# A change to a kernel

A Trainium2 kernel in raw Bass. Each change is traced through the code before it is run; then its result is given, and at the end why.

## The inputs

From the reference program:

~~~python
D_MODEL = 1024
BATCH = 1
SEQ = 256
DEPTH = 1
MIX_WIDTH = D_MODEL
CONV_WIDTH = MIX_WIDTH // 2
FFT_WIDTH = MIX_WIDTH - CONV_WIDTH
GROUP_DIM = 64
CONV_HEADS = CONV_WIDTH // GROUP_DIM
FFT_GROUPS = FFT_WIDTH // GROUP_DIM
IN_PROJ_WIDTH = 3 * CONV_WIDTH + FFT_WIDTH
CONV_K = 3
MEM_LEN = 256
XATTN_HEADS = 4
XATTN_HEAD_DIM = D_MODEL // XATTN_HEADS
N_EXPERTS = 32
TOP_K = 4
D_EXPERT = D_MODEL
SWIGLU_LIMIT = 7.0
SWIGLU_ALPHA = 1.702
ROW_BLOCK = 128
EPS = 1e-5
DEPTH_2 = 4
N_MIXERS = 3
ROPE_THETA = 500000.0
EPS_2 = 1e-6
Q_BLOCK = 128
MASK_VALUE = -1e30
A_HEADS = 8
A_HEAD_DIM = D_MODEL // A_HEADS // 2
A_V_DIM = 2 * A_HEAD_DIM
A_ROT = A_HEAD_DIM // 4
B_HEADS = 16
B_Q_RANK = 384
B_KV_RANK = 256
B_NOPE = 64
B_ROPE = 32
B_V = 64
C_GROUPS = ((128, 1), (512, 4), (2048, 16))
C_HEADS = 16
C_HEAD_DIM = 64
C_ROT = C_HEAD_DIM // 4
C_BLOCK = 64
FFN_DIM = -(-8 * D_MODEL // (3 * 256)) * 256
N_A = (DEPTH_2 + 2) // 3
N_B = (DEPTH_2 + 1) // 3
N_C = DEPTH_2 // 3
def setup_inputs(seed=0):
    out = dict(first_inputs(seed))
    for name, value in second_inputs(seed + 1).items():
        if name != "x":
            out[name + "_2"] = value
    return out
def setup_inputs(seed=0):
    import zlib
    import numpy as np
    out = dict(_drawn_inputs(seed))
    spreads = {}
    factors = {'norm_xattn': 8.0,
     'b_gate_up': 3.304,
     'b_down': 2.682,
     'final_norm_2': 2.829,
     'a_lambda_q2_2': 3.265,
     'a_subln_2': 3.262,
     'b_q_norm_2': 8.0,
     'b_kv_norm_2': 8.0}
    for name, (base, spread) in spreads.items():
        noise = np.random.default_rng([zlib.crc32(name.encode()), seed]).standard_normal(out[name].shape)
        drawn = base * np.exp(spread * noise) if base else spread * noise
        out[name] = jnp.asarray(drawn.astype(out[name].dtype))
    for name, factor in factors.items():
        out[name] = (out[name] * factor).astype(out[name].dtype)
    return out
~~~

## The kernel

This version passes the check below. Parts that the changes do not touch are left out, as marked.

~~~python
import math
import numpy as np
import concourse.bass as bass
from concourse import mybir
from contextlib import ExitStack
F32 = mybir.dt.float32
F32R = mybir.dt.float32r
I32 = mybir.dt.int32
ALU = mybir.AluOpType
ACT = mybir.ActivationFunctionType
AX = mybir.AxisListType
D = 1024
# ... lines 13 to 18 left out
GROUP = 64
E = 32
TOP = 4
CAP = 64
LEVELS = S // CAP
ITEMS = E + 16
FB = 22
EPS1, EPS2 = 1e-5, 1e-6
LIMIT, ALPHA = 7.0, 1.702
R = 4
SR = 2
UW = 2048
MSLOTS = 12
MASKED = -1e30
CONST = {}
def const_table():
    cols = []
    def put(name, a):
        a = np.asarray(a, np.float64).reshape(P, -1)
        CONST[name] = (sum(c.shape[1] for c in cols), a.shape[1])
        cols.append(a)
    put("ones", np.ones((P, P)))
    put("ident", np.eye(P))
    put("before", np.triu(np.ones((P, P)), 1))
    put("slot", np.tile(np.arange(CAP), (P, 2)))
# ... lines 44 to 51 stand in the diff
    near = np.abs(q - k) <= 64
    for name, ok in (("mask0", near), ("mask1", (q - k) % 4 == 0), ("mask2", (q - k) % 16 == 0)):
        m = np.where(ok, 0.0, MASKED * 8.0)
        put(name, m.reshape(NT, P, S).transpose(1, 0, 2) if name == "mask0" else m[0:P])
    return np.concatenate(cols, 1).astype(np.float32)
def dft_table():
    t = np.arange(S)
    ang = 2 * np.pi * ((t[:, None] * t[None, :]) % S) / S
    cs = np.concatenate([np.cos(ang), np.sin(ang)], 1) / math.sqrt(S)
    seq = cs.reshape(NT, P, 2 * S).transpose(1, 0, 2).reshape(P, -1)
    c = np.arange(GROUP)
    ang = 2 * np.pi * ((c[:, None] * c[None, :]) % GROUP) / GROUP
    two = np.eye(P // GROUP)
    own = [np.kron(two, f) / math.sqrt(GROUP) for f in (np.cos(ang), -np.sin(ang))]
    return np.concatenate([seq, *own], 1).astype(np.float32)
def rotation(head, at, r):
    m = np.zeros((head, head))
    for i in range(r):
# ... lines 70 to 82 stand in the diff
DFT = dft_table()
PARAM_SIZES = [
    ("norm_mix", 8), ("norm_mem", 8), ("norm_xattn", 8), ("norm_ffn", 8), ("norm_final", 8),
    ("g_conv", 4), ("g_fft", 4), ("conv_w", 12), ("attn", 32), ("ffn", 32), ("final2", 8),
    ("q_norm", 3), ("kv_norm", 2), ("subln", 2), ("b_router", 64), ("lam", 8 * 64),
]
PARAM = {}
_at = 0
for _n, _w in PARAM_SIZES:
    PARAM[_n] = _at
    _at += _w
NPARAM = _at
PRE = {"w_in": 0, "w_k": 8, "w_v": 12, "w_out": 16, "w_q": 20, "w_o": 24}
N_PRE = 28
POST = {}
_at = 0
LAYER_UNITS = {"a_qkv": 12, "a_o": 4, "b_a": 3, "b_q": 6, "b_k": 4, "b_v": 4, "b_o": 4, "c_qkv": 36, "c_o": 4}
LAYERS = [["a_qkv", "a_o"], ["b_a", "b_q", "b_k", "b_v", "b_o"], ["c_qkv", "c_o"], ["a_qkv", "a_o"]]
FFN_UNITS = FB + FB // 2
for _l, _names in enumerate(LAYERS):
    for _n in _names:
        POST[_n, _l] = _at
        _at += LAYER_UNITS[_n]
    POST["ffn", _l] = _at
    _at += FFN_UNITS
N_POST = _at
def program(nc, x, mem, consts, dft, params, pre, post, router, bgu, bdown, wgu, wdn, out):
    ctx = ExitStack()
    with ctx:
        def sb(name, shape, dt=F32):
            return ctx.enter_context(nc.sbuf_tensor(name, shape, dt))
        def sem(name):
            return ctx.enter_context(nc.semaphore(name))
# ... lines 116 to 141 left out
        bank = [ctx.enter_context(nc.psum_tensor(f"bank{b}", [P, 512], F32)) for b in range(8)]
        def c(name):
            a, n = CONST[name]
            return con[:, a:a + n]
        def g(name, k=0):
            return par[:, PARAM[name] + k:PARAM[name] + k + 1]
        def blocks(a, w=S):
            return a.rearrange("p (b n) -> p b n", n=w)
        def f32(a):
            return a.bitcast(F32)
        def area(at, n):
            return big[:, at * 256:(at + n) * 256]
        ones, ident = c("ones"), c("ident")
        s_x, s_mem, s_const = sem("x_loaded"), sem("mem_loaded"), sem("const_loaded")
        s_eps = sem("eps_set")
        pre_in = [sem(f"pre_in{i}") for i in range(R)]
        pre_done, pre_hi, pre_lo = sem("pre_unit_done"), sem("pre_unit_rounded"), sem("pre_unit_split")
        moe_in = [sem(f"moe_in{i}") for i in range(MSLOTS)]
        moe_used = sem("moe_unit_used")
        post_in = [sem(f"post_in{i}") for i in range(R)]
        post_done, post_hi, post_lo = sem("post_unit_done"), sem("post_unit_rounded"), sem("post_unit_split")
        s_nhi, s_nlo = sem("norm_rounded"), sem("norm_split")
        s_osp = sem("att_out_rounded")
        s_evac = sem("tile_evacuated")
        s_xadd = sem("residual_added")
        s_sq, s_sum, s_root, s_rstd, s_norm = (sem(n) for n in ("norm_squared", "norm_summed", "norm_root", "norm_rstd", "norm_ready"))
        s_hhi, s_hlo, s_hsq, s_hss, s_hsum, s_hroot, s_hrstd = (sem("hand_" + n) for n in ("rounded", "split", "squared", "reduced", "summed", "root", "rstd"))
        s_fg, s_full, s_fb = sem("ffn_gate_scaled"), sem("ffn_hidden"), sem("ffn_bank_done")
# ... lines 170 to 175 stand in the diff
        s_sig = sem("ffn_sigmoid")
        s_out = sem("out_written")
        block = ctx.enter_context(nc.Block())
        class Phase:
            def __init__(self, arrived, hi, lo, done, n):
                self.arrived, self.hi, self.lo, self.done, self.n = arrived, hi, lo, done, n
                self.width = {}
            def cols(self, u):
                return self.width.get(u, UW)
        PRE_PH = Phase(pre_in, pre_hi, pre_lo, pre_done, N_PRE)
        POST_PH = Phase(post_in, post_hi, post_lo, post_done, N_POST)
        for l_, names_ in enumerate(LAYERS):
            for n_ in names_:
                kc_ = {"b_q": 3, "b_k": 2, "b_v": 2}.get(n_, KB)
                for u_ in range(LAYER_UNITS[n_]):
                    POST_PH.width[POST[n_, l_] + u_] = kc_ * 256
        def split_act(act, ph, u, i=0, per=0):
            if u >= ph.n:
                return
            w = ph.cols(u)
            act.wait_ge(ph.arrived[u % R], 16 * (u // R + 1) + i * (16 * per // R))
# ... lines 197 to 218 left out
        def add_norm(name, src, dst, gain, n, eps, src_wait, dst_wait):
# ... lines 220 to 222 left out
            if isinstance(dst, tuple):
                dst, lo = dst
            split_base = sum(len(j["src"]) for j in NORMS if j["lo"] is not None)
            NORMS.append(dict(name=name, src=src, dst=dst, lo=lo, split_base=split_base, gain=gain, n=n, eps=eps, src_wait=src_wait, dst_wait=dst_wait, hands=hands))
            return len(NORMS) - 1
        def norm_ready(eng, j, k=None):
            n = len(NORMS[j]["src"]) if k is None else k + 1
            if NORMS[j]["lo"] is not None:
# ... lines 231 to 233 left out
        def norm_act(act, j):
# ... lines 235 to 239 left out
            if m["hands"]:
                act.wait_ge(s_hss, m["hands"])
# ... lines 242 to 248 left out
            if m["lo"] is not None:
# ... lines 250 to 262 left out
        def norm_dve(dve, j):
# ... lines 264 to 266 left out
            split = m["lo"] is not None
# ... lines 268 to 272 left out
            for k, a in enumerate(m["src"]):
                m["src_wait"](dve, k)
                dve.scalar_tensor_tensor(out[k], a, g(m["gain"][0], m["gain"][1] + k), rstd[:, :], ALU.mult, ALU.mult).then_inc(s_norm, 1)
# ... lines 276 to 279 left out
        class Link:
            n = 0
            def __call__(self, ins, dve):
                ins.then_inc(s_link, 1)
                self.n += 1
                dve.wait_ge(s_link, self.n)
# ... lines 286 to 297 left out
        def project_first(pe, ph, u, t, kind, src, hand):
# ... lines 299 to 302 left out
            for k in range(KB):
                xh, xl = src[k]
                pe.wait_ge(s_hhi, KB * hand.j + k + 1)
                for h in range(2):
                    cs = slice(h * P, (h + 1) * P)
                    oh = o[:, h * S:(h + 1) * S]
                    first = k == 0 and h == 0
                    if kind == "T":
                        pe.matmul(oh, wh[:, k, cs], xh, start=first, stop=False, skip_group_check=True)
                        pe.matmul(oh, wl[:, k, cs], xh, start=False, stop=False, skip_group_check=True)
                    else:
                        pe.matmul(oh, xh[:, cs], wh[:, k, :], start=first, stop=False, skip_group_check=True)
                        pe.matmul(oh, xh[:, cs], wl[:, k, :], start=False, stop=False, skip_group_check=True)
                pe.wait_ge(s_hlo, KB * hand.j + k + 1)
                for h in range(2):
                    cs = slice(h * P, (h + 1) * P)
                    oh = o[:, h * S:(h + 1) * S]
                    if kind == "T":
# ... lines 321 to 324 left out
        def project(pe, ph, u, t, kind, src, kc=KB, i=0, per=0, tper=None, between=None):
            wait_unit(pe, ph, u, i, per)
            tile_free(pe, t, i, per if tper is None else tper)
            wh, wl = (w_[:, u % SR, 0:kc * 256].rearrange("p (k n) -> p k n", k=kc) for w_ in (w_hi, w_lo))
            o = tile_bank(t)
            for h in range(2):
                if h and between is not None:
                    between(pe)
                if kind == "T":
# ... lines 334 to 337 left out
        class Hand:
            def __init__(self, gain, eps, ready, free=None, src=None):
# ... lines 340 to 343 left out
                self.splits = sum(len(m["src"]) for m in NORMS if m["lo"] is not None)
# ... lines 345 to 350 left out
            def square(self, act, i):
                if i == 0:
# ... lines 353 to 356 left out
                    if self.j:
                        act.wait_ge(s_hss, self.j)
                act.activation(sq[:, 2 * i:2 * i + 2, :], self.src[:, 2 * i:2 * i + 2, :], ACT.Square).then_inc(s_hsq, 1)
            def lo(self, dve, i):
                self.ready(dve, i)
                for k in (2 * i, 2 * i + 1):
                    dve.wait_ge(s_hhi, KB * self.j + k + 1)
                    dve.scalar_tensor_tensor(hl[:, k, :], self.src[:, k, :], g(self.gain[0], self.gain[1] + k), f32(ht[:, k, :]), ALU.mult, ALU.subtract).then_inc(s_hlo, 1)
            def reduce(self, dve):
# ... lines 366 to 368 left out
                dve.tensor_reduce(ssq[:, :], sq.rearrange("p k n -> p n k"), AX.X, ALU.add).then_inc(s_hss, 1)
            def total(self, pe):
                pe.wait_ge(s_hss, self.j + 1)
# ... lines 372 to 402 left out
                    h.lo(dve, i)
            stage(act=act_, dve=dve_)
        def tile_done(eng, ph, u, i=0, per=0):
            eng.wait_ge(ph.done, u + 1 + i * per)
        his = [ht[:, k, :] for k in range(KB)]
        los = [hl[:, k, :] for k in range(KB)]
        hts = list(zip(his, los))
        xts = [xt[:, k, :] for k in range(KB)]
        z = [area(k, 1) for k in range(12)]
        u_tok = area(12, 4).rearrange("p (t n) -> p t n", t=NT)
        pq = area(16, 8).rearrange("p (b n) -> p b n", n=2 * S)
        yf = [area(24 + k, 1) for k in range(CB)]
        yc = [area(28 + k, 1) for k in range(CB)]
        cv = big[:, 32 * 256:32 * 256 + CB * (S + 2)].rearrange("p (b n) -> p b n", n=S + 2)
        dft_s = area(64, 5)
        dft_seq = dft_s[:, 0:1024].rearrange("p (t n) -> p t n", t=NT)
        mt = [area(40 + k, 1) for k in range(KB)]
        kx = [area(48 + k, 1) for k in range(KB)]
        vx = area(56, 8).rearrange("p (t n) -> p t n", t=NT)
        qx = [area(64 + k, 1) for k in range(KB)]
        memt = blocks(area(40, 8))
# ... lines 424 to 429 stand in the diff
            return [(a[0][:, k, :], a[1][:, k, :]) for k in range(KB)]
        xadds = [0]
        STAGES = []
        def stage(pe=None, act=None, dve=None, sp=None):
            STAGES.append(dict(pe=pe, act=act, dve=dve, sp=sp))
        def loads(ph, dram, u0, n, width=UW):
            def run(sp):
                for u in range(u0, u0 + n):
                    if u >= R:
                        sp.wait_ge(ph.lo, u - R + 1)
                    sp.dma_start(ring[:, u % R, 0:width], dram[u, :, 0:width]).then_inc(ph.arrived[u % R], 16)
            return run
        def splits_act(ph, u0, n):
            def run(act):
                for u in range(u0, u0 + n):
                    split_act(act, ph, u + SR)
            return run
        def copy_stage(name, ph, dram, u0, kinds, src, src_ready, dests, kc=KB, hand=None):
            n = len(kinds)
            t0 = add_tiles(name, n)
            def pe_(pe):
                if hand is None:
                    src_ready(pe)
                for i in range(n):
                    if hand is not None and i == 0:
                        project_first(pe, ph, u0, t0, kinds[0], src, hand)
                    else:
                        project(pe, ph, u0 + i, t0 + i, kinds[i], src, kc, between=hand.total if hand is not None and i == 1 else None)
            def act_(act):
                for i in range(n):
                    split_act(act, ph, u0 + i + SR)
                    if hand is not None and i == 0:
                        hand.root(act)
            def dve_(dve):
                if hand is not None:
                    hand.reduce(dve)
                for i in range(n):
                    split_dve(dve, ph, u0 + i + SR)
                    if hand is not None and i == 0:
# ... lines 469 to 471 left out
                    if scale[0] is None:
                        dve.tensor_copy(dests[i], tb[:, :].rearrange("p (a n) -> p a n", a=2)).then_inc(s_evac, 1)
                    elif kinds[i] == "T":
                        dve.tensor_tensor(dests[i], tb[:, :].rearrange("p (a n) -> p a n", a=2), rows2, ALU.mult).then_inc(s_evac, 1)
                    else:
                        dve.tensor_scalar(dests[i][:, 0, :], tb[:, 0:S], column(0), None, ALU.mult)
                        dve.tensor_scalar(dests[i][:, 1, :], tb[:, S:2 * S], column(1), None, ALU.mult).then_inc(s_evac, 1)
            scale = [hand or (True if src_ready == "scaled" else None)]
            if src_ready == "scaled":
                src_ready = none
            stage(pe=pe_, dve=dve_, act=act_, sp=loads(ph, dram, u0, n, kc * 256))
            return t0 + n
        def resid_stage(name, ph, dram, u0, src, src_ready, gain=None, eps=None):
# ... lines 485 to 488 left out
            def pe_(pe):
                src_ready(pe)
                for i in range(4):
                    project(pe, ph, u0 + i, t0 + i, "T", src)
# ... lines 493 to 524 left out
        def none(*a):
# ... lines 526 to 528 left out
        def attention(name, heads, groups, twins, q, k, v, pv_parts, o_dst, scale, ready, masks=None, coef=None, o_free=None):
# ... lines 530 to 604 left out
            def maxes(dve, h):
# ... lines 606 to 622 left out
                dve.tensor_scalar(sm[:, m:m + 2 * twins], sm[:, m:m + 2 * twins], -scale, None, ALU.mult).then_inc(s_max, 1)
# ... lines 624 to 634 left out
            def norms(dve, h):
# ... lines 636 to 638 left out
                if twins == 2:
                    link(dve.tensor_scalar(sm[:, r + 2:r + 4], sm[:, r + 2:r + 4], coef, None, ALU.mult), dve)
                    for t in range(NT):
                        ins = dve.tensor_scalar(pr(h, 1)[:, t, :], pr(h, 1)[:, t, :], sm[:, r + 2 + t:r + 3 + t], None, ALU.mult)
                    link(ins, dve)
                    for t in range(NT):
                        ins = dve.scalar_tensor_tensor(pr(h)[:, t, :], pr(h)[:, t, :], sm[:, r + t:r + t + 1], pr(h, 1)[:, t, :], ALU.mult, ALU.add)
                else:
                    for t in range(NT):
                        ins = dve.tensor_scalar(pr(h)[:, t, :], pr(h)[:, t, :], sm[:, r + t:r + t + 1], None, ALU.mult)
# ... lines 649 to 656 left out
            def outs(dve, n):
                if o_free is not None and n == 0:
# ... lines 659 to 665 left out
                if isinstance(o_dst(n), tuple):
# ... lines 667 to 672 left out
                    dve.tensor_copy(o_dst(n), src).then_inc(s_o, 1)
            def dve_(dve):
                maxes(dve, 0)
                for h in range(heads):
                    if h + 1 < heads:
                        maxes(dve, h + 1)
                    norms(dve, h)
                    if h >= 1:
                        if not pairs:
                            outs(dve, h - 1)
                        elif h % 2 == 0:
                            outs(dve, h // 2 - 1)
                outs(dve, heads // 2 - 1 if pairs else heads - 1)
            def act_(act):
                exps(act, 0)
                for h in range(heads):
                    if h + 1 < heads:
                        exps(act, h + 1)
                    turned(act, h)
            stage(pe=pe_, act=act_, dve=dve_)
# ... lines 693 to 698 stand in the diff
            r0 = rope_count[0]
# ... lines 700 to 705 stand in the diff
                return sum(1 for x_ in spec[:l] if x_[1])
            turned_at = [l for l in range(n) if spec[l][1]]
            def wait_two_before(eng, l, i):
                a = index(l)
                if a >= 2:
                    eng.wait_ge(s_evac, t0 + turned_at[a - 2] + 1 + i * n)
                elif r0 or times > 1 or t0:
                    eng.wait_ge(s_evac, t0 + i * n)
            def place(l, i):
                kind, turned_, at, _ = spec[l]
                if kind == "T":
                    a = big[:, at * 256:at * 256 + 512] if isinstance(i, int) else big[:, bass.ds(i * (step * 256) + at * 256, 512)]
                    return a.rearrange("p (a n) -> p a n", a=2)
                m, o = at
                if isinstance(i, int):
                    a = big[:, m * 256:m * 256 + 2048]
                else:
# ... lines 723 to 728 stand in the diff
                pe.matmul(bank[1 + r % 2][:, :], R_, raw[:, r % 2, :], start=True, stop=True).then_inc(s_rot, 1)
            def body_pe(pe, i):
                for l in range(n):
                    if hand is not None and isinstance(i, int) and l == 0:
                        project_first(pe, ph, u0, t0, spec[0][0], src, hand)
                        continue
                    project(pe, ph, u0 + l, t0 + l, spec[l][0], src, kc, i, n, between=hand.total if hand is not None and isinstance(i, int) and l == 1 else None)
                    if l >= 1 and spec[l - 1][1]:
                        rot_one(pe, l - 1, i)
                if spec[n - 1][1]:
                    rot_one(pe, n - 1, i)
            def body_act(act, i):
                for l in range(n):
                    split_act(act, ph, u0 + l + SR, i, n)
                    if hand is not None and isinstance(i, int) and l == 1:
                        hand.root(act)
                    if l not in turned_at:
                        continue
                    r = r0 + index(l)
# ... lines 748 to 758 stand in the diff
                    if not (first and l == 1):
                        split_dve(dve, ph, u0 + l + SR, i, n)
                    if first and l == 0:
# ... lines 762 to 769 stand in the diff
                            dve.tensor_copy(place(l, i), b2).then_inc(s_evac, 1)
                        else:
                            dve.tensor_scalar(place(l, i)[:, 0, :], tb[:, 0:S], column(0), None, ALU.mult)
                            dve.tensor_scalar(place(l, i)[:, 1, :], tb[:, S:2 * S], column(1), None, ALU.mult).then_inc(s_evac, 1)
                        continue
                    r = r0 + index(l)
# ... lines 776 to 783 stand in the diff
            def pe_(pe):
                if hand is None:
                    src_ready(pe)
                body_pe(pe, 0)
                if times > 1:
                    with pe.Fori(1, times) as i:
                        body_pe(pe, i)
            def act_(act):
                body_act(act, 0)
                if times > 1:
                    with act.Fori(1, times) as i:
                        body_act(act, i)
            def dve_(dve):
                base = link.n
                body_dve(dve, 0, base, 0)
                if times > 1:
                    with dve.Fori(1, times) as i:
                        body_dve(dve, i, base, i * per_r)
                link.n = base + per_r * times
            def sp_(sp):
                if times == 1:
                    return loads(ph, dram, u0, n, kc * 256)(sp)
                with sp.Fori(0, times) as i:
# ... lines 807 to 811 left out
            return t0 + n * times
# ... lines 813 to 818 left out
        def ffn_stage(l, hand, gain, eps):
            u0 = POST["ffn", l]
# ... lines 821 to 834 left out
            def out_unit(pe, j, i=0):
                u = ou(j)
                last = j == FB // 2 - 1
                wait_unit(pe, POST_PH, u, i, UP)
# ... lines 839 to 851 left out
            def step_pe(pe, j, i=0):
                for u, q, o in in_order(j):
                    if o is not None:
                        out_unit(pe, o, i)
                    elif q == 0:
                        project_first(pe, POST_PH, u, t0, "T", hts, hand)
                    else:
                        project(pe, POST_PH, u, t0 + q, "T", hts, KB, i, UP, TP, between=hand.total if q == 1 else None)
            def each(eng, step):
                for j in (0, 1):
                    step(eng, j, 0)
                with eng.Fori(0, LOOPS) as i:
                    for j in range(2, 2 + JL):
                        step(eng, j, i)
                step(eng, FB // 2 - 1, 0)
# ... lines 867 to 879 left out
            def step_act(act, j, i):
                if j == 0:
                    split_act(act, POST_PH, gu(0) + SR)
                    hand.root(act)
                    split_act(act, POST_PH, gu(1) + SR)
# ... lines 885 to 889 left out
                for u, q, o in in_order(j):
                    if o is None:
                        sigmoid(act, q, i)
                    split_act(act, POST_PH, u + SR, i, UP)
                    if o is None:
                        round_hidden(act, q, i)
            def act_(act):
# ... lines 897 to 900 left out
                split_act(act, POST_PH, ou(FB // 2 - 1) + SR)
# ... lines 902 to 904 left out
            def scale_gate(dve, q, i):
# ... lines 906 to 909 left out
                dve.tensor_tensor(gsc[:, q % 2, :], tb[:, 0:S], rows, ALU.mult).then_inc(s_fg, 1)
                dve.wait_ge(s_fg, g0 + q + 1 + i * TP)
                dve.tensor_tensor(gup[:, q % 2, :], gsc[:, q % 2, :], tb[:, S:2 * S], ALU.mult)
            def hidden(dve, q, i, base):
                k = base + q + i * TP
                dve.wait_ge(s_sig, g0 + q + 1 + i * TP)
                dve.tensor_tensor(sr2[:, q % 2, :], sgm[:, q % 2, :], rows, ALU.mult).then_inc(s_link, 1)
                dve.wait_ge(s_link, k + 1)
                if g0 + q >= 2:
                    dve.wait_ge(s_hid, g0 + q - 1 + i * TP)
                dve.tensor_tensor(full[:, q % 2, :], gup[:, q % 2, :], sr2[:, q % 2, :], ALU.mult).then_inc(s_full, 1)
# ... lines 921 to 925 left out
            def step_dve(dve, j, i, base):
                if j == 0:
                    hand.reduce(dve)
                    split_dve(dve, POST_PH, gu(0) + SR)
# ... lines 930 to 933 left out
                    split_dve(dve, POST_PH, gu(1) + SR)
# ... lines 935 to 938 left out
                for u, q, o in in_order(j):
                    if o is None:
# ... lines 941 to 945 left out
                    split_dve(dve, POST_PH, u + SR, i, UP)
            def dve_(dve):
# ... lines 948 to 950 left out
                if not out_hand:
                    split_dve(dve, POST_PH, ou(FB // 2 - 1) + SR)
# ... lines 953 to 961 left out
                if out_hand:
                    out_hand.lo(dve, 3)
                    split_dve(dve, POST_PH, ou(FB // 2 - 1) + SR)
            def sp_(sp):
                loads(POST_PH, post, u0, 5)(sp)
                with sp.Fori(0, LOOPS) as i:
                    for n_ in range(UP):
                        u = u0 + 5 + n_
                        sp.wait_ge(post_lo, u - R + 1 + i * UP)
                        sp.dma_start(ring[:, u % R, :], post[bass.ds(i * UP + u, 1), :, :].rearrange("a p n -> (a p) n")).then_inc(post_in[u % R], 16)
                loads(POST_PH, post, u0 + 29, 4)(sp)
# ... lines 973 to 992 left out
        s_lam, s_lame, s_lamn = sem("lambda_sums"), sem("lambda_exps"), sem("lambda_ready")
        INIT = [0.8 - 0.6 * math.exp(-0.3 * i) for i in (0, 3)]
        def lam_dve(dve):
            a = PARAM["lam"]
            for n in range(4):
                lo = a + n * 128
                link(dve.tensor_tensor(lamw[:, :], par[:, lo:lo + 64], par[:, lo + 64:lo + 128], ALU.mult), dve)
# ... lines 1000 to 1003 left out
            for l in range(2):
                link(dve.tensor_tensor(lam_neg[:, l:l + 1], lam_e[:, 5 + 2 * l:6 + 2 * l], lam_e[:, 4 + 2 * l:5 + 2 * l], ALU.subtract), dve)
                dve.tensor_scalar(lam_neg[:, l:l + 1], lam_neg[:, l:l + 1], -INIT[l], None, ALU.add).then_inc(s_lamn, 1)
                dve.tensor_scalar(sub_g[:, l:l + 1], g("subln", l), 1.0 - INIT[l], None, ALU.mult).then_inc(s_lamn, 1)
# ... lines 1008 to 1024 left out
        dests = [blocks(area(2 * i, 2)) for i in range(6)] + [u_tok[:, :, 0:256], u_tok[:, :, 256:512]]
        t_in = copy_stage("w_in", PRE_PH, pre, PRE["w_in"], "TTTTTTNN", hts, none, dests, hand=h_mix)
        s_conv = sem("conv_ready")
# ... lines 1028 to 1045 left out
        def conv_dve(dve):
# ... lines 1047 to 1049 left out
            link(dve.tensor_tensor(cv[:, :, 1:S + 1], blocks(area(4, 4)), blocks(area(8, 4)), ALU.mult), dve)
            for b in range(CB):
                dve.tensor_scalar(yc[b], cv[:, b, 0:S], g("conv_w", b), None, ALU.mult)
            for w in (1, 2):
                link(dve.memset(small[:, 60:61], 0.0), dve)
                for b in range(CB):
                    dve.scalar_tensor_tensor(yc[b], cv[:, b, w:w + S], g("conv_w", 4 * w + b), yc[b], ALU.mult, ALU.add)
            link(dve.memset(small[:, 60:61], 0.0), dve)
            dve.tensor_tensor(blocks(area(28, 4)), blocks(area(28, 4)), blocks(area(0, 4)), ALU.mult).then_inc(s_conv, 1)
# ... lines 1059 to 1061 left out
        copy_stage("w_k", PRE_PH, pre, PRE["w_k"], "TTTT", hts, none, [blocks(area(48 + 2 * i, 2)) for i in range(4)], hand=h_mem)
        copy_stage("w_v", PRE_PH, pre, PRE["w_v"], "NNNN", hts, "scaled", [vx[:, :, i * 256:(i + 1) * 256] for i in range(4)])
        ys_ = rounded("mix", 0, 8)
        n_conv = norm_stage("conv", yc, ([a for a, _ in ys_[0:4]], [b for _, b in ys_[0:4]]), ("g_conv", 0), HALF, eps1, lambda eng, k: eng.wait_ge(s_conv, 1), lambda dve: dve.wait_ge(s_fpq, CB))
        n_fft = norm_stage("fft", yf, ([a for a, _ in ys_[4:8]], [b for _, b in ys_[4:8]]), ("g_fft", 0), HALF, eps1, lambda eng, k: eng.wait_ge(s_fpe, CB + k + 1), none)
        h_xa = resid_stage("w_out", PRE_PH, pre, PRE["w_out"], ys_, lambda pe: norm_ready(pe, n_fft), ("norm_xattn", 0), eps1)
        t_q = copy_stage("w_q", PRE_PH, pre, PRE["w_q"], "TTTT", hts, none, [blocks(area(64 + 2 * i, 2)) for i in range(4)], hand=h_xa)
# ... lines 1069 to 1073 left out
        t = resid_stage("w_o", PRE_PH, pre, PRE["w_o"], hts, lambda pe, o_n=o_n: pe.wait_ge(s_o, o_n))
        n_ffn = norm_stage("moe", xts, [area(56 + k, 1) for k in range(KB)], ("norm_ffn", 0), D, eps1, after_tiles(t), none)
# ... lines 1076 to 1087 left out
        pos_l, gate_l = (big[:, at:at + 256].rearrange("p (t l n) -> p t l n", t=NT, l=LEVELS) for at in (POS, GATE))
# ... lines 1089 to 1104 left out
        slots += [nc.alloc_sbuf_tensor_at(f"moe_w{k}", [P, UW], F32, offset=ht_at + UNIT * at)[:, :] for k, at in enumerate((3, 5, 4, 6, 0, 1, 2))]
        slots += [area(8, 8)]
        fours = [sem(n) for n in ("moe_const", "turned_tokens", "tokens_copied", "logits", "logit_max", "logit_exp", "gate_step", "positions", "item_list", "items_ready")]
        s_mc, s_ht, s_h2, s_lg, s_lm, s_le, s_gt, s_ps, s_il, s_items = fours
        (m_sel, m_gath, m_xg, m_bias, m_gue, m_th, m_g, m_u, m_sig, m_gs, m_h, m_ys, m_tsel, m_selt, m_scat, m_add, m_tab) = (
            sem("moe_" + n) for n in ("selected", "gathered", "rows_copied", "own_bias", "gate_up_copied", "gate_up_turned", "gate_cut", "up_cut",
                                      "sigmoid", "gate_times_sigmoid", "hidden", "result_copied", "selection_turned", "selection_copied",
                                      "scattered", "added", "table_loaded"))
        s_gtp, s_gtc, s_bd, s_bda = sem("gates_turned"), sem("gates_copied"), sem("down_bias_done"), sem("down_bias_added")
        s_big = sem("residual_after_moe")
# ... lines 1115 to 1282 left out
        def moe_dve(dve):
# ... lines 1284 to 1297 left out
            for t_ in range(NT):
                dve.tensor_scalar(st_[:, 4 + t_:5 + t_], top8[:, t_, 0:1], -1.0, None, ALU.mult).then_inc(s_lm, 1) if t_ else \
                    dve.tensor_scalar(st_[:, 4 + t_:5 + t_], top8[:, t_, 0:1], -1.0, None, ALU.mult)
# ... lines 1301 to 1309 left out
            ins = dve.tensor_scalar(st_[:, 0:2], st_[:, 0:2], -1.0, float(TOP), ALU.mult, ALU.add)
# ... lines 1311 to 1315 left out
            for t_ in range(NT):
                ins = dve.scalar_tensor_tensor(tmp[:, t_, :], eqs[cur][:, t_, 16:48], st_[:, t_:t_ + 1], equal[:, t_, :], ALU.is_le, ALU.mult)
# ... lines 1318 to 1323 left out
            link(dve.tensor_tensor(gates, gates, chosen, ALU.mult), dve)
            link(dve.tensor_reduce(st_[:, 8:10], gates, AX.X, ALU.add), dve)
            link(dve.reciprocal(st_[:, 10:12], st_[:, 8:10]), dve)
            for t_ in range(NT):
                ins = dve.tensor_scalar(gates[:, t_, :], gates[:, t_, :], st_[:, 10 + t_:11 + t_], None, ALU.mult)
# ... lines 1329 to 1332 left out
            link(dve.tensor_tensor(tmp, tmp, chosen, ALU.mult), dve)
# ... lines 1334 to 1340 left out
            dve.tensor_scalar(over[0:NC, 8:24], c("slot")[0:NC, 0:16], over[0:NC, 4:5], over[0:NC, 0:1], ALU.is_equal, ALU.mult).then_inc(s_il, 1)
# ... lines 1342 to 1353 left out
            def select(i, first=False):
                code = 0 if first else dve.value_load(items[0:1, bass.ds(i + 1, 1)], min_val=0, max_val=LEVELS * E - 1)
                for t_ in range(NT):
                    pc = big[:, POS + t_ * P:POS + t_ * P + 1] if first else big[:, bass.ds(POS + t_ * P + code, 1)]
                    gc = big[:, GATE + t_ * P:GATE + t_ * P + 1] if first else big[:, bass.ds(GATE + t_ * P + code, 1)]
                    dve.tensor_scalar(sel[:, t_, :], c("slot")[:, 0:CAP], pc, None, ALU.is_equal)
                    ins = dve.tensor_scalar(selw[:, t_, :], c("slot"), pc, gc, ALU.is_equal, ALU.mult)
# ... lines 1361 to 1366 left out
            def activate(f, i):
# ... lines 1368 to 1376 left out
                dve.tensor_tensor(gs[:, f % 2, :], g_s[:, f % 2, :], sg[:, f % 2, :], ALU.mult).then_inc(m_gs, 1)
# ... lines 1378 to 1380 left out
                dve.scalar_tensor_tensor(hid[:, 2 * f:2 * f + 2, :].rearrange("p k n -> p (k n)"), u_s[:, f % 2, :], 1.0 - LIMIT, gs[:, f % 2, :], ALU.max, ALU.mult).then_inc(m_h, 1)
# ... lines 1382 to 1390 left out
                activate(2, i)
                activate(3, i)
                for b_ in range(4):
                    dve.wait_ge(m_scat, 4 * i + b_ + 5)
                    p_ = (0, 2, 1, 3)[b_]
                    o = xt[:, 2 * p_:2 * p_ + 2, :]
                    dve.tensor_tensor(o, o, bank[(0, 1, 4, 5)[b_]][:, :].rearrange("p (a n) -> p a n", a=2), ALU.add).then_inc(m_add, 1)
            dve.wait_ge(m_add, 4 * n + 4)
            dve.memset(over[:, 60:61], 0.0).then_inc(s_big, 1)
        stage(pe=moe_pe, act=moe_act, dve=moe_dve, sp=moe_sp)
        moe_stage = lambda eng, k: eng.wait_ge(s_big, 1)
        first_splits(POST_PH)
        n_fin = norm_stage("first_final", xts, xts, ("norm_final", 0), D, eps1, moe_stage, none)
        oa_, ob_, oc_ = rounded("a_out", 40, 48), rounded("b_out", 44, 52), ys_
        sl = dict(sq=sem("subln_squared"), sm=sem("subln_summed"), rt=sem("subln_root"), rd=sem("subln_ready"), nm=sem("subln_scaled"), hi=sem("subln_rounded"))
        sl_n = [0]
        for l in range(4):
            if l == 0:
                h_a = Hand(("attn", 0), eps2, lambda eng, i: norm_ready(eng, n_fin, 2 * i + 1))
                hand_stage(h_a)
            h_ffn = (("ffn", 8 * l), eps2)
# ... lines 1412 to 1418 stand in the diff
                                lambda h, j, t_: [area(h, 1)[64 * j:64 * j + 64, t_ * P:(t_ + 1) * P]],
                                lambda h, j: [area(8 + h, 1)[64 * j:64 * j + 64, :]],
                                lambda h, ch, part: va[:, ch, h * P:(h + 1) * P], "one",
                                lambda n: oa[n], 64 ** -0.5, lambda pe, t=t: pe.wait_ge(s_evac, t), coef=lam_neg[:, lam:lam + 1])
                def sub_act(act, k=sl_n[0], o_n=o_n):
                    for h in range(8):
                        act.wait_ge(s_o, o_n - 8 + h + 1)
                        act.activation(sq[:, h, :], oa[h], ACT.Square).then_inc(sl["sq"], 1)
                    for b in range(4):
                        act.wait_ge(sl["sm"], 4 * k + b + 1)
                        act.activation(area(32 + 2 * b, 2), bank[b][:, :], ACT.Sqrt, bias=eps2[:, 0:1], scale=1.0 / P).then_inc(sl["rt"], 1)
                    for h in range(8):
                        act.wait_ge(sl["nm"], 8 * k + h + 1)
                        act.activation(oa_[h][0], oa[h], ACT.Copy).then_inc(sl["hi"], 1)
                def sub_pe(pe, k=sl_n[0], o_n=o_n):
                    pe.wait_ge(s_o, o_n)
                    for h in range(8):
                        pe.wait_ge(sl["sq"], 8 * k + h + 1)
                        mm = pe.matmul(bank[h // 2][:, (h % 2) * S:(h % 2 + 1) * S], ones, sq[:, h, :], start=True, stop=True)
                        if h % 2:
                            mm.then_inc(sl["sm"], 1)
                def sub_dve(dve, k=sl_n[0], lam=lam):
                    for b in range(4):
                        dve.wait_ge(sl["rt"], 4 * k + b + 1)
                        link(dve.reciprocal(area(32 + 2 * b, 2), area(32 + 2 * b, 2)), dve)
                        for h in (2 * b, 2 * b + 1):
                            dve.scalar_tensor_tensor(oa[h], oa[h], sub_g[:, lam:lam + 1], area(32 + h, 1), ALU.mult, ALU.mult).then_inc(sl["nm"], 1)
# ... lines 1446 to 1450 left out
                h_f = resid_stage(f"a_o{l}", POST_PH, post, POST["a_o", l], oa_, lambda pe, n=sl_n[0]: pe.wait_ge(sl["rd"], 8 * n), *h_ffn)
            elif l == 1:
                t = copy_stage("b_a", POST_PH, post, POST["b_a", l], "TTT", hts, none, [blocks(area(2 * i, 2)) for i in range(3)], hand=h_a)
                lat = lambda eng, k, t=t: eng.wait_ge(s_evac, t)
                s_kr, s_krd = sem("k_rope_rotated"), sem("k_rope_ready")
# ... lines 1456 to 1458 left out
                def kr_dve(dve):
                    dve.wait_ge(s_kr, 1)
                    dve.tensor_tensor(area(14, 1), area(5, 1), c("cs_b")[:, 0:S], ALU.mult)
                    link(dve.tensor_tensor(area(15, 1), bank[1][:, 0:S], c("cs_b")[:, S:2 * S], ALU.mult), dve)
                    dve.tensor_tensor(area(6, 1), area(14, 1), area(15, 1), ALU.add).then_inc(s_krd, 1)
                    dve.wait_ge(s_krd, 1)
                stage(pe=kr_pe, dve=kr_dve)
                n_q = norm_stage("b_q", [area(k, 1) for k in range(3)], (his[0:3], los[0:3]), ("q_norm", 0), 384, eps2, lat, none)
                n_kv = norm_stage("b_kv", [area(3 + k, 1) for k in range(2)], (his[3:5], los[3:5]), ("kv_norm", 0), 256, eps2, lat, none)
                spec = [("T", i >= 4, 16 + 2 * i, 0) for i in range(6)]
                rope_stage("b_qb", POST_PH, post, POST["b_q", l], spec, hts[0:3], lambda pe, n=n_q: norm_ready(pe, n), c("rot_b"), c("cs_b"), kc=3)
                kvs = hts[3:5]
                copy_stage("b_k", POST_PH, post, POST["b_k", l], "TTTT", kvs, lambda pe, n=n_kv: norm_ready(pe, n), [blocks(area(28 + 2 * i, 2)) for i in range(4)], kc=2)
                vb = area(36, 8).rearrange("p (t n) -> p t n", t=NT)
                t = copy_stage("b_v", POST_PH, post, POST["b_v", l], "NNNN", kvs, none, [vb[:, :, i * 256:(i + 1) * 256] for i in range(4)], kc=2)
                quad = [0, 2, 1, 3]
                o_n = attention("b", 16, 1, 1,
                                lambda h, j, t_: [area(16 + h // 2, 1)[64 * (h % 2):64 * (h % 2) + 64, t_ * P:(t_ + 1) * P],
                                                  area(24 + h // 4, 1)[32 * quad[h % 4]:32 * quad[h % 4] + 32, t_ * P:(t_ + 1) * P]],
                                lambda h, j: [area(28 + h // 2, 1)[64 * (h % 2):64 * (h % 2) + 64, :], area(6, 1)[32 * quad[h % 4]:32 * quad[h % 4] + 32, :]],
                                lambda h, ch, part: vb[:, ch, h * 64:h * 64 + 64], "half",
                                lambda n: ob_[n], 96 ** -0.5, lambda pe, t=t: pe.wait_ge(s_evac, t))
# ... lines 1481 to 1487 stand in the diff
                                lambda h, j, t_: [area(8 * j + h // 2, 1)[64 * (h % 2):64 * (h % 2) + 64, t_ * P:(t_ + 1) * P]],
                                lambda h, j: [area(24 + 8 * j + h // 2, 1)[64 * (h % 2):64 * (h % 2) + 64, :]],
                                lambda h, ch, part: vc[ch // 2][:, ch % 2, h * 64:h * 64 + 64], "half",
                                lambda n: oc_[n], 64 ** -0.5, lambda pe, t=t: pe.wait_ge(s_evac, t), masks=masks)
                h_f = resid_stage("c_o", POST_PH, post, POST["c_o", l], oc_, lambda pe, o_n=o_n: pe.wait_ge(s_o, o_n), *h_ffn)
            h_a = ffn_stage(l, h_f, ("attn", 8 * l + 8) if l < 3 else None, eps2)
        src_wait = after_tiles(h_a)
        n_last = norm_stage("last", xts, [area(k, 1) for k in range(KB)], ("final2", 0), D, eps2, src_wait, none)
        def last_sp(sp):
            norm_ready(sp, n_last)
            sp.dma_start(out, blocks(area(0, 8))).then_inc(s_out, 16)
            sp.wait_ge(s_out, 16)
        stage(sp=last_sp)
        @block.sync
        def _(sp):
            for st in STAGES:
                if st["sp"]:
                    st["sp"](sp)
        @block.tensor
        def _(pe):
# ... lines 1508 to 1523 left out
def lay_out(inputs):
# ... lines 1525 to 1527 left out
    def col(v):
        return v.reshape(-1, P).T
# ... lines 1530 to 1544 left out
    post = []
    for l in range(4):
        if l in (0, 3):
            post += units(a["a_w_qkv_2"][l // 3]) + units(a["a_w_o_2"][l // 3])
        elif l == 1:
            w = a["b_w_a_2"][0]
            post += units(np.concatenate([w[:, :640], w[:, 640:], w[:, 640:], w[:, 640:], w[:, 640:]], 1))
            q = a["b_w_qb_2"][0].reshape(384, 16, 96)
            order = [4 * b + o for b in range(4) for o in (0, 2, 1, 3)]
            post += units(np.concatenate([q[:, :, :64].reshape(384, 1024), q[:, order, 64:].reshape(384, 512)], 1))
            kv = a["b_w_kvb_2"][0].reshape(256, 16, 128)
            post += units(kv[:, :, :64].reshape(256, 1024)) + units(kv[:, :, 64:].reshape(256, 1024))
            post += units(a["b_w_o_2"][0])
        else:
            post += units(a["c_w_qkv_2"][0]) + units(a["c_w_o_2"][0])
        gu, dn = gate_up(a["f_w_gu_2"][l], FB * P), rows(a["f_w_out_2"][l])
        post += [gu[0], gu[1]]
        for j in range(1, FB // 2):
            post += [gu[2 * j], gu[2 * j + 1], dn[j - 1]]
        post.append(dn[FB // 2 - 1])
# ... lines 1565 to 1570 left out
    return {
        "xin": channels(a["x"][0]), "memin": channels(a["mem"][0]), "consts": CONSTS, "dft": DFT, "params": params,
        "pre": np.stack(pre), "post": np.stack(post),
# ... lines 1574 to 1579 left out
def kernel(**inputs):
# ... lines 1581 to 1586 left out
    program(nc, aps["xin"], aps["memin"], aps["consts"], aps["dft"], aps["params"], aps["pre"], aps["post"],
# ... lines 1588 to 1591 left out
~~~

## The check

Each version is built for the chip and then run in the instruction-level simulator with its race detector on. The run must end, and the outputs must be finite and agree with the reference within bounds. A version can fail by a data race, a semaphore race, a deadlock, NaN or inf, wrong values, a read of memory that it has not written, or a refusal by the build. The simulator fills memory that was never written with NaN and refuses most reads of bytes that still belong to an earlier tile.

## Change 1, to the kernel above

~~~diff
--- before.py
+++ after.py
@@ -44,8 +44,7 @@
     put("code", (E + np.arange(P))[:, None])
     put("expert", (np.arange(P) % E)[:, None])
     put("limit", (CAP * (1 + np.arange(P) // E))[:, None])
-    put("rot_ac", rotation(64, 0, 8))
-    put("cs_ac", rope_table(64, 0, 8))
+    put("cs_ac", rope_table(64, 0, 8, -1.0))
     put("rot_b", rotation(32, 0, 16))
     put("cs_b", rope_table(32, 0, 16))
     q, k = np.arange(S)[:, None], np.arange(S)[None, :]
@@ -70,13 +69,13 @@
         m[at + r + i, at + i] = -1.0
         m[at + i, at + r + i] = 1.0
     return np.kron(np.eye(P // head), m)
-def rope_table(head, at, r):
+def rope_table(head, at, r, first=1.0):
     pos = np.arange(S, dtype=np.float32)
     inv = (np.float32(500000.0) ** (-np.arange(0, 2 * r, 2, dtype=np.float32) / np.float32(2 * r))).astype(np.float32)
     ang = (pos[:, None] * inv[None, :]).astype(np.float32).astype(np.float64)
     c, s = np.ones((head, S)), np.zeros((head, S))
     c[at:at + r], c[at + r:at + 2 * r] = np.cos(ang).T, np.cos(ang).T
-    s[at:at + r], s[at + r:at + 2 * r] = np.sin(ang).T, np.sin(ang).T
+    s[at:at + r], s[at + r:at + 2 * r] = first * np.sin(ang).T, np.sin(ang).T
     c, s = np.tile(c, (P // head, 1)), np.tile(s, (P // head, 1))
     return np.concatenate([c, s], 1)
 CONSTS = const_table()
@@ -170,6 +169,7 @@
         s_hid = sem("ffn_hidden_rounded")
         s_tab = sem("rope_table_scaled")
         s_link = sem("dve_step")
+        s_swap, s_blank = sem("rope_swapped"), sem("rope_rows_blank")
         s_raw, s_rot = sem("rope_raw"), sem("rope_rotated")
         s_fpq, s_fpe, s_fy = sem("fft_seq_done"), sem("fft_seq_copied"), sem("fft_group_done")
         s_sc, s_max, s_exp, s_prob, s_tr, s_pt, s_pv, s_o = (sem("att_" + n) for n in ("scores", "max", "exp", "prob", "turned", "probt", "pv", "out"))
@@ -424,6 +424,7 @@
         raw = probt[:, 0:1024].rearrange("p (a n) -> p a n", a=2)
         flat = prob[:, :, :].rearrange("p a n -> p (a n)")
         scaled = flat[:, 0:512]
+        swapped = flat[:, 512:1536].rearrange("p (a n) -> p a n", a=2)
         m1, m2 = (blocks(flat[:, at:at + 512]) for at in (2048, 2560))
         def rounded(name, hi, lo):
             a = [nc.alloc_sbuf_tensor_at(name + n, [P, KB, S], F32R, offset=big_at + at * S * 4) for n, at in (("_hi", hi), ("_lo", lo))]
@@ -693,6 +694,7 @@
             return base["o"] + (heads // 2 if pairs else heads)
         rope_count = [0]
         table_count = [0]
+        swap_count = [0]
         def rope_stage(name, ph, dram, u0, spec, src, src_ready, rot, tabs, kc=KB, times=1, step=0, hand=None):
             n = len(spec)
             t0 = add_tiles(name, n * times)
@@ -700,6 +702,12 @@
             per_r = sum(1 for x_ in spec if x_[1])
             rope_count[0] += per_r * times
             R_ = rot
+            w0 = swap_count[0]
+            tables0 = table_count[0]
+            if hand is not None:
+                table_count[0] += 1
+            if rot is None:
+                swap_count[0] += per_r * times
             tabs_ = tabs if hand is None else scaled
             cos2, sin2 = (tabs_[:, a * S:(a + 1) * S].unsqueeze(1).to_broadcast([P, 2, S]) for a in range(2))
             def index(l):
@@ -723,6 +731,8 @@
                     a = big[:, bass.ds(i * (step * 256) + m * 256, 2048)]
                 return a.rearrange("p (t n) -> p t n", t=NT)[:, :, o * 256:(o + 1) * 256]
             def rot_one(pe, l, i):
+                if R_ is None:
+                    return
                 r = r0 + index(l)
                 pe.wait_ge(s_raw, r + 1 + i * per_r)
                 wait_two_before(pe, l, i)
@@ -748,11 +758,20 @@
                     tile_done(act, ph, u0 + l, i, n)
                     wait_two_before(act, l, i)
                     act.activation(raw[:, r % 2, :], tile_bank(t0 + l)[:, :], ACT.Copy).then_inc(s_raw, 1)
+                    if R_ is None:
+                        if hand is not None and isinstance(i, int) and l == 0:
+                            act.wait_ge(s_blank, tables0 + 1)
+                        act.wait_ge(s_raw, r + 1 + i * per_r)
+                        for at in (0, 64):
+                            act.dma_start(swapped[at:at + 8, r % 2, :], raw[at + 8:at + 16, r % 2, :]).then_inc(s_swap, 16)
+                            act.dma_start(swapped[at + 8:at + 16, r % 2, :], raw[at:at + 8, r % 2, :]).then_inc(s_swap, 16)
             def body_dve(dve, i, base, dyn):
                 k = 0
                 first = hand is not None and isinstance(i, int)
                 if first:
                     hand.reduce(dve)
+                    dve.wait_ge(s_hss, hand.j + 1)
+                    dve.memset(swapped, 0.0).then_inc(s_blank, 1)
                 for l in range(n):
                     tb = tile_bank(t0 + l)
                     b2 = tb[:, :].rearrange("p (a n) -> p a n", a=2)
@@ -762,8 +781,7 @@
                         split_dve(dve, ph, u0 + 1 + SR, i, n)
                         hand.rstd(dve, t0)
                         dve.tensor_tensor(blocks(scaled), blocks(tabs), rows2, ALU.mult).then_inc(s_tab, 1)
-                        dve.wait_ge(s_tab, 1 + table_count[0])
-                        table_count[0] += 1
+                        dve.wait_ge(s_tab, tables0 + 1)
                     if not spec[l][1]:
                         tile_done(dve, ph, u0 + l, i, n)
                         if hand is None:
@@ -776,8 +794,12 @@
                     dve.wait_ge(s_raw, r + 1 + i * per_r)
                     dve.wait_ge(s_evac, t0 + l + i * n)
                     dve.tensor_tensor(m1, blocks(raw[:, r % 2, :]), cos2, ALU.mult)
-                    dve.wait_ge(s_rot, r + 1 + i * per_r)
-                    dve.tensor_tensor(m2, blocks(bank[1 + r % 2][:, :]), sin2, ALU.mult).then_inc(s_link, 1)
+                    if R_ is None:
+                        dve.wait_ge(s_swap, 64 * (w0 + index(l) + 1) + i * (64 * per_r))
+                    else:
+                        dve.wait_ge(s_rot, r + 1 + i * per_r)
+                    turned_rows = swapped[:, r % 2, :] if R_ is None else bank[1 + r % 2][:, :]
+                    dve.tensor_tensor(m2, blocks(turned_rows), sin2, ALU.mult).then_inc(s_link, 1)
                     k += 1
                     dve.wait_ge(s_link, base + k + dyn)
                     dve.tensor_tensor(place(l, i), m1, m2, ALU.add).then_inc(s_evac, 1)
@@ -1412,7 +1434,7 @@
             if l in (0, 3):
                 lam = 0 if l == 0 else 1
                 spec = [("T", True, 2 * i) for i in range(8)] + [("N", False, (16, i)) for i in range(4)]
-                t = rope_stage(f"a_qkv{l}", POST_PH, post, POST["a_qkv", l], [(*x_, 0) for x_ in spec], hts, none, c("rot_ac"), c("cs_ac"), hand=h_a)
+                t = rope_stage(f"a_qkv{l}", POST_PH, post, POST["a_qkv", l], [(*x_, 0) for x_ in spec], hts, none, None, c("cs_ac"), hand=h_a)
                 va = area(16, 8).rearrange("p (t n) -> p t n", t=NT)
                 oa = [area(24 + h, 1) for h in range(8)]
                 o_n = attention(f"a{l}", 8, 1, 2,
@@ -1481,7 +1503,7 @@
                 h_f = resid_stage("b_o", POST_PH, post, POST["b_o", l], ob_, lambda pe, o_n=o_n: pe.wait_ge(s_o, o_n), *h_ffn)
             else:
                 spec = [("T", True, 2 * i, 0) for i in range(4)] + [("T", True, 24 + 2 * i, 0) for i in range(4)] + [("N", False, (48, i), 0) for i in range(4)]
-                t = rope_stage("c_qkv", POST_PH, post, POST["c_qkv", l], spec, hts, none, c("rot_ac"), c("cs_ac"), times=3, step=8, hand=h_a)
+                t = rope_stage("c_qkv", POST_PH, post, POST["c_qkv", l], spec, hts, none, None, c("cs_ac"), times=3, step=8, hand=h_a)
                 vc = [area(48 + 8 * j, 8).rearrange("p (t n) -> p t n", t=NT) for j in range(3)]
                 masks = [c(f"mask{j}") for j in range(3)]
                 o_n = attention("c", 16, 3, 1,
~~~

### Trace

1. Hunks in order.
   - Constants: `rot_ac` is dropped and `cs_ac` is built with `first=-1.0`.
   - `rope_table` gains a sign on the first half of the sine rows.
   - New semaphores: `s_swap`, `s_blank`.
   - New view: `swapped`, columns 512 to 1535 of `prob`.
   - Rope stage setup: `swap_count`, `w0`, `tables0`; `table_count` now moves when the stage is built.
   - `rot_one` returns at once when `R_ is None`.
   - `body_act` issues four DMAs per turned tile.
   - `body_dve` adds a wait on `s_hss` and a memset of `swapped`; the `s_tab` target becomes `tables0 + 1`; the second operand becomes `swapped` under a wait on `s_swap`.
   - The `a_qkv` and `c_qkv` calls pass `None`. The `b_qb` call, not in the diff, still passes `c("rot_b")`.

2. Is the arithmetic of the swap right? In `rotation(64, 0, 8)` the entries are `m[8+i, i] = -1` and `m[i, 8+i] = 1`. The matmul computes lhsT.T @ rhs, so output row i is minus raw row 8+i, and output row 8+i is raw row i. The DMAs put `raw[at + 8:at + 16]` into rows at to at+7 and `raw[at:at + 8]` into rows at+8 to at+15, for at = 0 and 64. Rows 0 to 7 then meet minus sine, and rows 8 to 15 meet plus sine. The products match. Other rows have sine 0 and need finite data, which the memset supplies. Every printed use of `rot_ac` has been replaced.

3. Are the buffers disjoint? `scaled` takes columns 0 to 511, `swapped` 512 to 1535, `m1` 2048 to 2559 and `m2` 2560 to 3071. Slot r % 2 of `swapped` is 512 columns, the shape of `raw[:, r % 2, :]`. The declarations of `prob` and `probt` are left out, so their dtypes cannot be checked for a DMA cast. `m1` and `scaled` already use the same storage as vector outputs.

4. Is `s_blank` balanced? One increment comes from each stage with a hand, since `first` needs an integer i. `tables0` is 0 for `a_qkv0`, 1 for `c_qkv` and 2 for `a_qkv3`; the targets are 1, 2 and 3. The b stage has no hand and moves neither count. The `s_tab` targets are the same 1, 2, 3.
   Could ACT and DVE block each other at l = 0? ACT copies the tile, waits for `s_blank`, issues the DMAs and reaches `hand.root` at l = 1. DVE does `hand.reduce`, waits for its own `s_hss` increment and runs the memset before any wait on the root. `act.wait_ge(s_blank, tables0 + 1)` is met early, so there is no cycle here.

5. Are slots reused safely? Tile r+2 overwrites `raw` and `swapped` slot r % 2. Before this ACT runs `wait_two_before`, whose target `t0 + turned_at[a - 2] + 1` is the evacuation of tile r. DVE makes that evacuation after its `s_swap` wait, and so after the DMAs that read `raw` and wrote `swapped`, if that wait really proves them finished.

6. Does it prove that? Each tile adds 4 × 16 = 64 to the one `s_swap`, and DVE waits for `64 * (w0 + index(l) + 1)`. For the first tile the target is 64. ACT may issue the second tile's four DMAs without any wait on the first tile's: for a = 1 `wait_two_before` asks only for `t0` or more, and the `s_raw` wait concerns ACT's own copy. The Trainium skill's DMA page states that completion is not FIFO per issuing engine, and that two DMAs in flight on one semaphore can let the wait pass before the earlier one has landed. So part of the second tile's 64 can meet the first tile's target. This is a semaphore race possible from layer 0 on. Its appearance depends on whether the two groups overlap, or on whether the detector judges by order alone. A projected tile lasts dozens of matmuls, so actual overlap is not assured.

7. What did the early return in `rot_one` take away? The skipped body ends with `pe.matmul(bank[1 + r % 2]...).then_inc(s_rot, 1)`. In stages with `rot` None, nothing printed increments `s_rot` any more. Which waits use it? `dve.wait_ge(s_rot, r + 1 + i * per_r)` stays on the branch with a rotation matrix, where `r = r0 + index(l)` and `r0 = rope_count[0]`. Is `rope_count` still advanced by the stages without a matrix? Yes: `rope_count[0] += per_r * times` stands unguarded, as context.

8. Run by hand. Layer 0, `a_qkv0`: eight turned units, `r0` = 0, `rope_count` becomes 8. `s_raw` rises to 8, `s_swap` to 512, `s_rot` stays 0.
   Layer 1, `b_qb`: the spec has T units with `i >= 4` turned, so two turned tiles, `r0` = 8 and `per_r` = 2. For l = 4, r = 8. ACT copies the tile and `s_raw` reaches 9. PE in `rot_one` waits for `s_raw` 9, which is met, and issues the matmul, taking `s_rot` from 0 to 1. DVE then runs `m1` and waits for `s_rot` at 8 + 1 = 9.
   For l = 5, r = 9. ACT and PE first go through `wait_two_before`, with a = 1 and target `t0`, already met; at most one more increment follows and `s_rot` reaches 2.

9. Can any other instruction bring `s_rot` to 9? The key rotation in layer 1 uses `s_kr`, on which `kr_dve` waits. Later, `c_qkv` and `a_qkv3` have `rot` None and never increment `s_rot`. Only the two matmuls of `b_qb` do, so the final value is 2. DVE waits for 9 forever, the tile of unit 4 is never evacuated, and PE and ACT later stop behind DVE.
   Before the change the eight matmuls of layer 0 supplied the offset of 8. The new swap path got its own offset `w0`, but the matmul path got no separate count.

10. Remaining places. `wait_two_before` uses `s_evac`, still incremented by each tile's last add. In the loop of `c_qkv`, `per_r` = 8, so each trip moves the `s_swap` target by 512, equal to 8 tiles of 64; with `w0` = 8 the first target is 576, following 512 from layer 0. Those counts agree, subject to step 6. The first operand of `m2` is now in SBUF, legal for the vector engine.

11. Weighing. Two faults stand. The shared `s_swap` is a possible ordering fault, met earlier in layer 0 if the detector catches it. The missing `s_rot` increments are certain on every schedule: 9 is asked for, and 2 is the most that can come. The forecast is a hang in layer 1's query rope stage, with a semaphore race report on `s_swap` as the main alternative.

Verdict before the run: it deadlocks (chance of passing: 2 in 100).

### Result

The version failed with a semaphore race.

~~~text
SemaphoreRace: DVE (I-15340) waits for semaphore $154 rope_swapped >= 64, which can be met by Activation (I-12516) (incremented it to 16), Activation (I-12517) (incremented it to 32), Activation (I-12518) (incremented it to 48), Activation (I-12519) (incremented it to 64) and also by Activation (I-12530) (incremented it to 80), Activation (I-12531) (incremented it to 96), Activation (I-12532) (incremented it to 112), Activation (I-12533) (incremented it to 128): on hardware the wait may pass after either.
~~~

## Trying a fix

Step 6 found it: the wait for `rope_swapped` at 64 belongs to the first tile; the increments to 80 through 128 are the second tile's. Each slot of `swapped` needs its own count. The `s_rot` shortfall of steps 8 and 9 needs an offset without swap tiles.

~~~diff
--- before.py
+++ after.py
@@ -170,5 +170,5 @@
         s_tab = sem("rope_table_scaled")
         s_link = sem("dve_step")
-        s_swap, s_blank = sem("rope_swapped"), sem("rope_rows_blank")
+        s_swap, s_blank = [sem(f"rope_swapped{b_}") for b_ in range(2)], sem("rope_rows_blank")
         s_raw, s_rot = sem("rope_raw"), sem("rope_rotated")
         s_fpq, s_fpe, s_fy = sem("fft_seq_done"), sem("fft_seq_copied"), sem("fft_group_done")
@@ -764,6 +764,6 @@
                         act.wait_ge(s_raw, r + 1 + i * per_r)
                         for at in (0, 64):
-                            act.dma_start(swapped[at:at + 8, r % 2, :], raw[at + 8:at + 16, r % 2, :]).then_inc(s_swap, 16)
-                            act.dma_start(swapped[at + 8:at + 16, r % 2, :], raw[at:at + 8, r % 2, :]).then_inc(s_swap, 16)
+                            act.dma_start(swapped[at:at + 8, r % 2, :], raw[at + 8:at + 16, r % 2, :]).then_inc(s_swap[r % 2], 16)
+                            act.dma_start(swapped[at + 8:at + 16, r % 2, :], raw[at:at + 8, r % 2, :]).then_inc(s_swap[r % 2], 16)
             def body_dve(dve, i, base, dyn):
                 k = 0
@@ -796,7 +796,7 @@
                     dve.tensor_tensor(m1, blocks(raw[:, r % 2, :]), cos2, ALU.mult)
                     if R_ is None:
-                        dve.wait_ge(s_swap, 64 * (w0 + index(l) + 1) + i * (64 * per_r))
+                        dve.wait_ge(s_swap[r % 2], 64 * ((w0 + index(l)) // 2 + 1) + i * (32 * per_r))
                     else:
-                        dve.wait_ge(s_rot, r + 1 + i * per_r)
+                        dve.wait_ge(s_rot, r - w0 + 1 + i * per_r)
                     turned_rows = swapped[:, r % 2, :] if R_ is None else bank[1 + r % 2][:, :]
                     dve.tensor_tensor(m2, blocks(turned_rows), sin2, ALU.mult).then_inc(s_link, 1)
~~~

Tile r+2 reaches its slot's semaphore only after `s_evac` of tile r, hence after DVE's wait. All `r0`, `w0` and swap `per_r` are even, so each slot gets half the tiles and 32 * `per_r` per trip. In `b_qb`, `r0 - w0` is 0, giving `s_rot` targets 1 and 2. Risks are one more semaphore and unprinted overlaps of `prob` or `probt` that the first failure hid. Both seem smaller than the chance of a clean run. Chance of passing: 80 in 100.

The patched version passed the check.

The passing run confirms that neither the semaphore race nor the hang in `b_qb` occurs; it was not made on a chip. The patch cures both by counting exactly, adds no wait, and keeps the next tile's DMAs free to overlap. It gives up one more semaphore. `r - w0` was tested only together with the slot semaphores, and no other printed place needs the same repair.

## Why change 1 failed

The rule comes from the Trainium skill's DMA page: a wait can pass early when two DMAs in flight share a semaphore, so each in-flight slot needs its own. Before the change each turned tile raised `s_rot` once, from matmuls of one in-order engine. A chip could read `swapped` rows not yet written, if the groups overlap.

The second fault's rule: a wait's offset must count only stages that raise its semaphore.

The trace in hindsight. Step 6 found the reported race, with the right target and reason. Step 11 went wrong in ranking it: "a possible ordering fault, met earlier in layer 0 if the detector catches it". It left the report in doubt, as step 6 did with "Its appearance depends on whether the two groups overlap, or on whether the detector judges by order alone". The check lists a semaphore race as a failure of its own, and the message shows that the detector reports a wait that different increments can meet. The printed code already showed two unordered groups able to meet 64 in layer 0. The hang lies in layer 1, later on the same queues, so the race comes first.

Steps 8 and 9 hold by the printed code, but the hang they predict was never seen in a run: the failing version stopped at the race, and the patched version already carries `r - w0 + 1`.

Step 5 left slot reuse conditional on the `s_swap` wait. With that wait unsound, reuse in the failing version was unproved too. In the patched version the wait on `s_swap[r % 2]` supplies the missing proof.

To carry over. When a change puts successive groups of DMAs on one semaphore, check that the next group's DMAs are issued only after the wait on the previous ones has passed, or only after the previous ones are known to be complete. If neither holds and a wait asks for the earlier group's count alone, so that the next group's increments can also meet it, expect the race at the first such wait, ahead of any hang in a later stage.
